# A change to a kernel

A Trainium2 kernel in Tile for eight cores. Each change is traced through the code before it is run; then its result is given, and at the end why.

## The reference

~~~python
import jax, jax.numpy as jnp
from jax import lax
import numpy as np
D_MODEL = 1024
BATCH = 1
SEQ = 256
DEPTH = 2
D_MIX = D_MODEL
SB_WIDTH = D_MIX // 2
CONV_WIDTH = D_MIX - SB_WIDTH
SB_HEAD_DIM = 64
SB_HEADS = SB_WIDTH // SB_HEAD_DIM
CONV_K = 3
Q_BLOCK = 128
D_FF = 7 * D_MODEL // 2
N_EXPERTS = 8
TOP_K = 2
D_PLE = 256
N_DENSE = (DEPTH + 1) // 2
N_MOE = DEPTH // 2
D_IN_PROJ = 3 * SB_WIDTH + 3 * CONV_WIDTH
EPS = 1e-6
kernel_name = "hybrid_stickbreak_shortconv_moe_ple"
def rmsnorm(x, g):
    xf = x.astype(jnp.float32)
    y = xf * lax.rsqrt(jnp.mean(xf * xf, axis=-1, keepdims=True) + EPS)
    return (y * g.astype(jnp.float32)).astype(x.dtype)
def stick_breaking_attention(q, k, v):
    bsz, nh, s_len, dh = q.shape
    dtype = q.dtype
    qf = q.astype(jnp.float32)
    kf = k.astype(jnp.float32)
    vf = v.astype(jnp.float32)
    scale = 1.0 / np.sqrt(dh).astype(np.float32)
    n_blocks = s_len // Q_BLOCK
    q_blocks = qf.reshape(bsz, nh, n_blocks, Q_BLOCK, dh).transpose(2, 0, 1, 3, 4)
    key_pos = jnp.arange(s_len)
    def one_block(args):
        q_blk, blk_idx = args
        z = jnp.einsum('bhqd,bhkd->bhqk', q_blk, kf) * scale
        q_pos = blk_idx * Q_BLOCK + jnp.arange(Q_BLOCK)
        causal = key_pos[None, :] < q_pos[:, None]
        log_beta = jax.nn.log_sigmoid(z)
        log_one_minus = jnp.where(causal, jax.nn.log_sigmoid(-z), 0.0)
        later = lax.cumsum(log_one_minus, axis=3, reverse=True) - log_one_minus
        weights = jnp.where(causal, jnp.exp(log_beta + later), 0.0)
        return jnp.einsum('bhqk,bhkd->bhqd', weights, vf)
    out = lax.map(one_block, (q_blocks, jnp.arange(n_blocks)))
    out = out.transpose(1, 2, 0, 3, 4).reshape(bsz, nh, s_len, dh)
    return out.astype(dtype)
def causal_depthwise_conv(u, w, bias):
    ch = u.shape[-1]
    rhs = w.reshape(CONV_K, 1, ch).astype(u.dtype)
    out = lax.conv_general_dilated(
        u, rhs, window_strides=(1,), padding=[(CONV_K - 1, 0)],
        dimension_numbers=('NWC', 'WIO', 'NWC'), feature_group_count=ch)
    return out + bias.astype(u.dtype)
def swiglu(x, w1, w3, w2):
    return (jax.nn.silu(x @ w1) * (x @ w3)) @ w2
def moe_swiglu(x, router_w, w1, w3, w2):
    bsz, s_len, d = x.shape
    xt = x.reshape(bsz * s_len, d)
    logits = (xt @ router_w).astype(jnp.float32)
    top_vals, top_idx = lax.top_k(logits, TOP_K)
    gates = jax.nn.softmax(top_vals, axis=-1)
    combine = jnp.sum(jax.nn.one_hot(top_idx, N_EXPERTS, dtype=jnp.float32)
                      * gates[..., None], axis=1).astype(x.dtype)
    out = jnp.zeros_like(xt)
    for e in range(N_EXPERTS):
        out = out + combine[:, e:e + 1] * swiglu(xt, w1[e], w3[e], w2[e])
    return out.reshape(bsz, s_len, d)
def setup_float32(seed: int = 0) -> dict:
    key = jax.random.key(0)
    ks = jax.random.split(key, 24)
    def nrm(k, shape, scale):
        return jax.random.normal(k, shape, jnp.float32) * scale
    def gain(k, shape):
        return 1.0 + 0.02 * jax.random.normal(k, shape, jnp.float32)
    return {
        "x": nrm(ks[0], (BATCH, SEQ, D_MODEL), 1.0),
        "p": nrm(ks[1], (DEPTH, BATCH, SEQ, D_PLE), 1.0),
        "mix_norm_g": gain(ks[2], (DEPTH, D_MODEL)),
        "w_in": nrm(ks[3], (DEPTH, D_MODEL, D_IN_PROJ), D_MODEL ** -0.5),
        "q_norm_g": gain(ks[4], (DEPTH, SB_HEAD_DIM)),
        "k_norm_g": gain(ks[5], (DEPTH, SB_HEAD_DIM)),
        "conv_w": nrm(ks[6], (DEPTH, CONV_K, CONV_WIDTH), CONV_K ** -0.5),
        "conv_b": nrm(ks[7], (DEPTH, CONV_WIDTH), 0.02),
        "attn_out_g": gain(ks[8], (DEPTH, SB_WIDTH)),
        "conv_out_g": gain(ks[9], (DEPTH, CONV_WIDTH)),
        "w_o": nrm(ks[10], (DEPTH, D_MIX, D_MODEL), D_MIX ** -0.5),
        "ffn_norm_g": gain(ks[11], (DEPTH, D_MODEL)),
        "dense_w1": nrm(ks[12], (N_DENSE, D_MODEL, D_FF), D_MODEL ** -0.5),
        "dense_w3": nrm(ks[13], (N_DENSE, D_MODEL, D_FF), D_MODEL ** -0.5),
        "dense_w2": nrm(ks[14], (N_DENSE, D_FF, D_MODEL), D_FF ** -0.5),
        "router_w": nrm(ks[15], (N_MOE, D_MODEL, N_EXPERTS), D_MODEL ** -0.5),
        "moe_w1": nrm(ks[16], (N_MOE, N_EXPERTS, D_MODEL, D_FF), D_MODEL ** -0.5),
        "moe_w3": nrm(ks[17], (N_MOE, N_EXPERTS, D_MODEL, D_FF), D_MODEL ** -0.5),
        "moe_w2": nrm(ks[18], (N_MOE, N_EXPERTS, D_FF, D_MODEL), D_FF ** -0.5),
        "ple_norm_g": gain(ks[19], (DEPTH, D_MODEL)),
        "ple_gate_w": nrm(ks[20], (DEPTH, D_MODEL, D_MODEL), D_MODEL ** -0.5),
        "ple_proj_w": nrm(ks[21], (DEPTH, D_PLE, D_MODEL), D_PLE ** -0.5),
    }
def reference_float32(x, p, mix_norm_g, w_in, q_norm_g, k_norm_g, conv_w, conv_b,
              attn_out_g, conv_out_g, w_o, ffn_norm_g, dense_w1, dense_w3, dense_w2,
              router_w, moe_w1, moe_w3, moe_w2, ple_norm_g, ple_gate_w, ple_proj_w):
    bsz, s_len, _ = x.shape
    h = x
    for i in range(DEPTH):
        a = rmsnorm(h, mix_norm_g[i])
        proj = a @ w_in[i]
        q, k, v = (proj[..., 0:SB_WIDTH],
                   proj[..., SB_WIDTH:2 * SB_WIDTH],
                   proj[..., 2 * SB_WIDTH:3 * SB_WIDTH])
        off = 3 * SB_WIDTH
        u, c_gate, b_gate = (proj[..., off:off + CONV_WIDTH],
                             proj[..., off + CONV_WIDTH:off + 2 * CONV_WIDTH],
                             proj[..., off + 2 * CONV_WIDTH:off + 3 * CONV_WIDTH])
        def heads(t):
            return t.reshape(bsz, s_len, SB_HEADS, SB_HEAD_DIM).transpose(0, 2, 1, 3)
        qh = rmsnorm(heads(q), q_norm_g[i])
        kh = rmsnorm(heads(k), k_norm_g[i])
        vh = heads(v)
        attn = stick_breaking_attention(qh, kh, vh)
        attn = attn.transpose(0, 2, 1, 3).reshape(bsz, s_len, SB_WIDTH)
        conv = b_gate * causal_depthwise_conv(c_gate * u, conv_w[i], conv_b[i])
        mixed = jnp.concatenate([rmsnorm(attn, attn_out_g[i]),
                                 rmsnorm(conv, conv_out_g[i])], axis=-1)
        h = h + mixed @ w_o[i]
        f = rmsnorm(h, ffn_norm_g[i])
        if i % 2 == 0:
            j = i // 2
            h = h + swiglu(f, dense_w1[j], dense_w3[j], dense_w2[j])
        else:
            j = i // 2
            h = h + moe_swiglu(f, router_w[j], moe_w1[j], moe_w3[j], moe_w2[j])
        gate = jax.nn.sigmoid(rmsnorm(h, ple_norm_g[i]) @ ple_gate_w[i])
        h = h + gate * (p[i] @ ple_proj_w[i])
    return h
_drawn_inputs = setup_float32
def setup_float32(seed=0):
    import zlib
    import numpy as np
    out = dict(_drawn_inputs(seed))
    spreads = {}
    factors = {'q_norm_g': 3.925,
     'k_norm_g': 7.594,
     'attn_out_g': 2.98,
     'conv_out_g': 2.71,
     'ple_norm_g': 29.512,
     'ffn_norm_g': 3.111}
    for name, (base, spread) in spreads.items():
        noise = np.random.default_rng([zlib.crc32(name.encode()), seed]).standard_normal(out[name].shape)
        drawn = base * np.exp(spread * noise) if base else spread * noise
        out[name] = __import__('jax').numpy.asarray(drawn.astype(out[name].dtype))
    for name, factor in factors.items():
        out[name] = (out[name] * factor).astype(out[name].dtype)
    return out
def setup_inputs():
    return {k: jnp.asarray(v).astype(jnp.bfloat16) for k, v in setup_float32(0).items()}
def reference(**inputs):
    out = reference_float32(**{k: v.astype(jnp.float32) for k, v in inputs.items()})
    return jax.tree.map(lambda v: v.astype(jnp.bfloat16), out)
~~~

## The kernel

This version passes the check below. Parts that the changes do not touch are left out, as marked.

~~~python
from concourse import mybir
import concourse.bass as bass
AX = ("core_a", "core_b", "hbm")
BF = mybir.dt.bfloat16
F16 = mybir.dt.float16
F32 = mybir.dt.float32
F32R = mybir.dt.float32r
U32 = mybir.dt.uint32
I32 = mybir.dt.int32
AF = mybir.ActivationFunctionType
ALU = mybir.AluOpType
EPS = 1e-6
# ... lines 13 to 30 left out
def kernel(tc, ins, outs):
    nc = tc.nc
    V, S, T, P = nc.vector, nc.scalar, nc.tensor, nc.gpsimd
    from contextlib import ExitStack
    with ExitStack() as es:
        cst = es.enter_context(tc.sbuf_pool(name="cst", bufs=1))
        tmp = es.enter_context(tc.sbuf_pool(name="tmp", bufs=1))
        ring = es.enter_context(tc.sbuf_pool(name="ring", bufs=NR))
        early_es = ExitStack()
        early = early_es.enter_context(tc.sbuf_pool(name="early", bufs=1))
        psp = es.enter_context(tc.psum_pool(name="psp", bufs=2))
        def pA(shape=(128, 512), dt=F32):
            return psp.tile(list(shape), dt, name="pA")
        def pB(shape=(128, 512), dt=F32):
            return psp.tile(list(shape), dt, name="pB")
        def pS(shape=(128, 512), dt=F32):
            return psp.tile(list(shape), dt, name="pS")
# ... lines 48 to 51 left out
        def table(name, after=()):
            t = S.preload_act_table_set(name)
            for a in after:
                tc.add_manual_dep(t.ins, a.ins.name, NOSYNC, reason="table")
            es.enter_context(tc.issue_after(t.ins))
        ET = mybir.EngineType
        es.enter_context(tc.manual_schedule(engines={ET.PE, ET.Activation, ET.DVE}))
        table("natural_log_exp_and_others")
        mxd = cst.tile([128, 2, 8, 128], F16, name="mxd")
        h1d = cst.tile([128, 2, 8, 128], F16, name="h1d")
# ... lines 62 to 75 stand in the diff
        def exchange(dst, src, **kw):
            s = cc.sems[semi[0]]
            semi[0] += 1
            inc = cc.remote_dma_broadcast_einops(dst, src, remote_sem=s, **kw)
            cc.wait_inc(s, inc, acquire=[dst])
        def allgather(dst, src):
            exchange(dst, src, repeat="R p f -> S p R f")
        def alltoall(dst, src):
            exchange(dst, src, rearrange="R p S f -> S p R f")
        pend = []
        mark_t = cst.tile([128, 1], F32, name="mark_t")
        def window(n):
            if not n:
                return
            trig = cc.last_trigger
            m = P.memset(mark_t[:], 0.0)
            tc.add_manual_dep(m.ins, trig.ins.name, NOSYNC, reason="window")
            for _ in range(n):
                if pend:
                    i = pend.pop(0)()
                    tc.add_manual_dep(i.ins, m.ins.name, SYNC, reason="window")
# ... lines 97 to 102 stand in the diff
        D2 = P.dma_start
        L(out=xt[:, 0, :], in_=xr[:, 0, :])
        L(out=xt[:, 1, :], in_=xr[:, 1, :])
        pid_sp = nc.sync.partition_id()
        nc.scalar.dma_start(out=G[0:16, :], in_=ins["mix_norm_g"].rearrange("l (j p) -> (l j) p", p=128))
        win = [early.tile([128, 8, 6, 64], BF, name=f"win{l}") for l in range(2)]
        def win_loads(l):
            v = ins["w_in"][l].rearrange("(j p) (s n) -> p j s n", p=128, s=6)
            return [
                (lambda slot=slot, seg=seg: L(out=win[l][:, :, slot, :], in_=v[:, :, seg, bass.ds(pid_sp * 64, 64)]))
                for slot, seg in ((0, 0), (1, 3), (2, 1), (3, 4), (4, 2), (5, 5))
            ]
        for f in win_loads(0):
            f()
        xo = early.tile([128, 2, 128], BF, name="xo")
        L(out=xo[:], in_=xr[:, :, bass.ds(pid_sp * 128, 128)])
        D2(out=G[64:66, 0:64], in_=ins["q_norm_g"][:, :])
        D2(out=G[66:68, 0:64], in_=ins["k_norm_g"][:, :])
        D2(out=G[64:70, 64:128], in_=ins["conv_w"].rearrange("l i c -> (l i) c"))
# ... lines 122 to 129 stand in the diff
            return [
                lambda: L(out=wo[l][0:64], in_=ins["w_o"][l, 0:512].rearrange("(r p) n -> p r n", p=64)),
                lambda: L(out=wo[l][64:128], in_=ins["w_o"][l, 512:1024].rearrange("(r p) n -> p r n", p=64)),
            ]
        def gw_loads(l):
            return [lambda: L(out=gw[l][:], in_=ins["ple_gate_w"][l].rearrange("(j p) n -> p j n", p=128))]
# ... lines 136 to 138 left out
        dw3 = ring.tile([128, 4096], BF, name="wk")
        dw2 = ring.tile([128, 4096], BF, name="wk")
        w1v = dw1[:, 0:3584].rearrange("p (j f) -> p j f", j=8)
        w3v = dw3[:, 0:3584].rearrange("p (j f) -> p j f", j=8)
        w2v = dw2[0:112].rearrange("p (k n) -> p k n", k=4)
        for t, nm in ((w1v, "dense_w1"), (w3v, "dense_w3")):
            v = ins[nm][0].rearrange("(j p) f -> p j f", p=128)
# ... lines 146 to 165 stand in the diff
        def moe_load(nm, g, hh):
            def go():
                if hh == 0:
                    k = len(mw)
                    mw[nm, g] = (late2[0] if NR <= k < NR + NL else ring).tile([128, 4096], BF, name="wk")
# ... lines 171 to 182 left out
        idb = cst.tile([128, 128], BF, name="idb")
        V.tensor_scalar(out=idb[:], in0=d[:], scalar1=0.0, scalar2=None, op0=ALU.is_equal)
        onb = cst.tile([128, 128], BF, name="onb")
        V.memset(onb[:], 1.0)
        epsc = cst.tile([128, 1], F32, name="epsc")
        V.memset(epsc[:], EPS)
        on32 = cst.tile([128, 64], F32, name="on32")
# ... lines 190 to 192 left out
        GT = cst.tile([128, 72], F32, name="GT")
        warm0 = pW((128, 128))
        for _ in range(14):
            T.matmul(warm0[:], onb[:], onb[:], start=True, stop=True)
        xT = early.tile([128, 2, 8, 128], F16, name="xT")
        sqx = tmp.tile([128, 2, 8, 128], BF, name="sq")
        for b in range(2):
            for h in range(2):
                hs = slice(h * 4, h * 4 + 4)
# ... lines 202 to 210 left out
        for _ in range(8):
            T.matmul(warm0[:], onb[:], onb[:], start=True, stop=True)
        idh = cst.tile([128, 128], F16, name="idh")
# ... lines 214 to 225 left out
        obd = cst.tile([128, 128], BF, name="obd")
# ... lines 227 to 229 left out
        mhalf = cst.tile([128, 2], F32, name="mhalf")
        P.memset(mhalf[:], -0.5)
        io8 = cst.tile([128, 8], F32, name="io8")
# ... lines 233 to 245 stand in the diff
                V.tensor_scalar(out=t3[:, j].bitcast(F16), in0=t3[:, j], scalar1=GT[:, col + j : col + j + 1], scalar2=None, op0=ALU.mult)
        def scale_win(l, js):
            for j in js:
                w = win[l][:, j].rearrange("p s n -> p (s n)")
                V.tensor_scalar(out=w.bitcast(F16), in0=w, scalar1=GT[:, l * 8 + j : l * 8 + j + 1], scalar2=None, op0=ALU.mult)
        def squares(src, b):
            sq = sqt[0]
            V.tensor_tensor(out=sq[:, b, 0:3], in0=src[:, b, 0:3], in1=src[:, b, 0:3], op=ALU.mult)
            S.activation(sq[:, b, 5:8], src[:, b, 5:8], AF.Square)
            V.tensor_tensor(out=sq[:, b, 3:5], in0=src[:, b, 3:5], in1=src[:, b, 3:5], op=ALU.mult)
        sqt = [None]
        def new_sq():
            sqt[0] = tmp.tile([128, 2, 8, 128], BF, name="sq")
            return sqt[0]
        JS = (0, 1, 2, 5, 6, 7, 3, 4)
        def warm(n, ps=None):
            if ps is None:
                ps = pW((128, 128))
            for _ in range(n):
                T.matmul(ps[:, 0:128], onb[:], onb[:], start=True, stop=True)
        def colsum(ps, sq, b, ones):
            for i, j in enumerate(JS):
                T.matmul(ps, ones, sq[:, b, j], start=(i == 0), stop=(i == 7))
        def rsq(out, in_, scale, lnt=None):
            t = out if lnt is None else lnt
            S.activation(t, in_, AF.Ln, bias=epsc[0 : out.shape[0]], scale=scale)
            return S.activation(out, t, AF.Exp, scale=-0.5)
        hres = [None]
        hres[0] = early.tile([128, 2, 128], F32, name="hresx")
        def own_x():
            ps = pS((128, 2, 128), BF)
# ... lines 277 to 282 stand in the diff
        hi = slice(64, 128)
        lo = slice(0, 64)
        def mix(l, hT, sq, hooks):
            w = win[l]
            for b in range(2):
                if sq is None:
                    sq = new_sq()
                if l:
                    squares(hT, b)
            def hook(name):
                for f in hooks.get(name, ()):
                    f()
            def W(m, j):
                t = w[:, j, 2 * m : 2 * m + 2, :].rearrange("p a n -> p (a n)")
                return t.bitcast(F16) if l else t
            pq = [pA((128, 2, 128)) for b in range(2)]
# ... lines 299 to 425 stand in the diff
            o = [pA((128, 128)) for b in range(2)]
            scr = pW((128, 128))
            r = early.tile([128, 2, 128], F16, name="rm")
            lnt = early.tile([128, 2, 128], F32, name="lnm")
            ms = early.tile([128, 2, 8, 128], F16, name="big")
            for b in range(2):
                squares(mxd, b)
            for f in hooks:
                f()
            for b in range(2):
                colsum(s[b][:], sq, b, obd[:])
                rsq(r[:, b], s[b][:], 1.0 / 512, lnt[:, b])
# ... lines 438 to 462 stand in the diff
            def second(k, b):
                for m in range(8):
                    T.matmul(o[b * 2 + m // 4][:, m % 4], w2v[:, k, m * 128 : m * 128 + 128], a[0:112, k, b], start=(k == 0 and m % 4 == 0), stop=(k == 3), skip_group_check=True)
# ... lines 466 to 472 stand in the diff
                V.tensor_tensor(out=u1[0:112], in0=y[0:112, 0], in1=r[0:112], op=ALU.mult)
                sg = early.tile([128, 2, 128], F32, name="sg", bufs=2)
                last[:] = [S.activation(sg[0:112], u1[0:112], AF.Silu)]
                u3 = early.tile([128, 2, 128], F32, name="u3", bufs=2)
                V.tensor_tensor(out=u3[0:112], in0=y[0:112, 1], in1=r[0:112], op=ALU.mult)
                V.tensor_tensor(out=a[0:112, f], in0=u3[0:112], in1=sg[0:112], op=ALU.mult)
                for g in hooks.get(f, ()):
# ... lines 480 to 495 stand in the diff
            for b in range(2):
                second(0, b)
            y3 = pA((128, 2, 2, 128))
            for b in range(2):
                first(3, y3, b)
            act(2, y2)
# ... lines 502 to 512 left out
        def ple_pT(l):
# ... lines 514 to 517 left out
            pT = early.tile([128, 2, 2, 128], BF, name="pT")
            V.tensor_copy(pT[:], ps[:])
            return pT
        pp0 = early.tile([128, 2, 128], F32, name="pp0")
        pp1 = cst.tile([128, 2, 128], F32, name="pp1")
        def ple_proj0():
            pT = ple_pT(0)
# ... lines 525 to 531 stand in the diff
            for b in range(2):
                for k in range(2):
                    T.matmul(ps[:, b], pT[:, k, b], pw[:, 1, k], start=(k == 0), stop=(k == 1))
            V.tensor_scalar(out=pp1[:], in0=ps[:], scalar1=0.5, scalar2=None, op0=ALU.mult)
        mix(
            0,
            xT,
# ... lines 539 to 562 stand in the diff
                3: [lambda: scale_rows(gw[0], 32)],
            }
        )
        ple_proj0()
        warm(8)
        ps = [pS((128, 128)) for b in range(2)]
        h2 = early.tile([128, 2, 128], F32, name="h2r")
        pay = tmp.tile([128, 2, 128], F16, name="hpay")
        for b in range(2):
            for j in range(8):
                T.matmul(ps[b][:], idh[:], ffd[:, b, j], start=(j == 0), stop=(j == 7))
            V.tensor_tensor(out=pay[:, b], in0=ps[b][:], in1=h1[:, b], op=ALU.add)
            allgather(h2d[:, b], pay[:, b])
        for b in range(2):
            V.tensor_tensor(out=h2[:, b], in0=ps[b][:], in1=h1[:, b], op=ALU.add)
# ... lines 578 to 620 stand in the diff
        for b in range(2):
            ps = pS((128, 128))
            lg = pB((128, 9))
            T.transpose(ps[:], hg[:, b], idf[:])
            T.matmul(lg[:, 0:8], hg[:, b], rw32[:], start=True, stop=True)
            T.matmul(lg[:, 8:9], hs[:, b], on32[:, 0:1], start=True, stop=True)
            S.copy(pay1[:, b, 0:64].bitcast(F16), ps[:])
            V.tensor_copy(pay1[:, b, 64:73], lg[:])
            allgather(tkd[:, b], pay1[:, b])
        early_es.close()
        late = es.enter_context(tc.sbuf_pool(name="late", bufs=1, reuse_waits="tile"))
        late2.append(es.enter_context(tc.sbuf_pool(name="late2", bufs=NL, reuse_waits="tile")))
        window(60)
        ps = pA((128, 2, 128))
        for b in range(2):
# ... lines 636 to 642 stand in the diff
        V.tensor_reduce(out=red[:], in_=tkd[:, :, :, 64:73].rearrange("p b r e -> p b e r"), axis=mybir.AxisListType.X, op=ALU.add)
        rt = small([128, 2], "rt")
        rsq(rt[:], red[:, :, 8], 1.0 / 1024)
        mxv = small([128, 2, 8], "mxv")
        for b in range(2):
            V.max(mxv[:, b], red[:, b, 0:8])
        mkb = small([128, 2, 8], "mkb", BF)
        V.tensor_tensor(out=mkb[:], in0=red[:, :, 0:8], in1=mxv[:, :, 1:2].broadcast_to([128, 2, 8]), op=ALU.is_ge)
        ps = pS((128, 2, 8))
# ... lines 652 to 656 left out
        V.tensor_tensor(out=sr[:], in0=mkb[:], in1=rt[:].unsqueeze(2).broadcast_to([128, 2, 8]), op=ALU.mult)
# ... lines 658 to 663 left out
        pos = small([128, 2, 8], "pos")
        V.tensor_copy(pos[:], ps[:])
        g2 = small([128, 2, 2], "g2")
# ... lines 667 to 673 stand in the diff
            for j in range(4):
                for b in range(2):
                    T.matmul(ps[:, j], tkd[:, b, q * 4 + j, 0:64].bitcast(F16), sel[:, b], start=(b == 0), stop=(b == 1))
# ... lines 677 to 683 stand in the diff
        cm = late.tile([128, 8, 2, C], F16, name="cm")
        combT = late.tile([128, 8, 2, 128], F16, name="combT")
        def down(g, h):
# ... lines 687 to 758 left out
        def finish_layer(main):
# ... lines 760 to 762 left out
            pay = tmp.tile([128, 2, 128], F16, name="hpay")
# ... lines 764 to 776 left out
            sq = new_sq()
            g = pA((128, 2, 128))
            ssq = pS((128, 2))
            r = small([128, 2], "rt")
            sg = tmp.tile([128, 2, 128], F32, name="sgp")
# ... lines 782 to 856 left out
        with tc.If(fullest > C):
            y2 = late.tile([128, 8, 2, 128], F16, name="y2")
            z2 = V.memset(y2[:], 0.0)
            for st in stores:
                tc.add_manual_dep(z2.ins, st.ins.name, SYNC, reason="the output buffer is received into again")
# ... lines 862 to 868 left out
~~~

## The check

Each version is built for the chip and then run in the instruction-level simulator with its race detector on. The run must end, and the outputs must be finite and agree with the reference within bounds. A version can fail by a data race, a semaphore race, a deadlock, NaN or inf, wrong values, a read of memory that it has not written, or a refusal by the build. The simulator fills memory that was never written with NaN and refuses most reads of bytes that still belong to an earlier tile. Tile gives a tile its slot at its first write; tiles of one tag take their slots in the order in which the code first writes them, while other ready work may be reordered; a deadlock over slots is found when the kernel is built.

## Change 1, to the kernel above

~~~diff
--- before.py
+++ after.py
@@ -62,14 +62,15 @@
         ffd = cst.tile([128, 2, 8, 128], F16, name="ffd")
         h2d = cst.tile([128, 2, 8, 128], F16, name="h2d")
         h3d = h1d
+        ssd = cst.tile([128, 8, 2], F32, name="ssd")
         tkd = cst.tile([128, 2, 8, 80], F32, name="tkd")
         yyd = ffd[:, 0]
         oud = mxd[:].bitcast(BF)
         cc = es.enter_context(
             tc.collective(
                 replica_groups=[list(range(8))],
-                shared_outs=[t[:] for t in (mxd, h1d, ffd, h2d, tkd)],
-                sems=25,
+                shared_outs=[t[:] for t in (mxd, h1d, ssd, ffd, h2d, tkd)],
+                sems=26,
             )
         )
         semi = [0]
@@ -97,6 +98,7 @@
         pid_v = nc.vector.partition_id()
         G = cst.tile([72, 128], BF, name="G")
         V.memset(G[:], 0.0)
+        G2 = cst.tile([32, 128], BF, name="G2")
         xt = early.tile([128, 2, 1024], BF, name="xt")
         xr = ins["x"][0].rearrange("(b p) d -> p b d", p=128)
         L = nc.sync.dma_start
@@ -122,8 +124,8 @@
         D2(out=G[70:72, 64:128], in_=ins["conv_b"][:, :])
         D2(out=G[48:64, 0:64], in_=ins["attn_out_g"].rearrange("l (r p) -> (l r) p", p=64))
         D2(out=G[48:64, 64:128], in_=ins["conv_out_g"].rearrange("l (r p) -> (l r) p", p=64))
-        D2(out=G[16:32, :], in_=ins["ffn_norm_g"].rearrange("l (j p) -> (l j) p", p=128))
-        D2(out=G[32:48, :], in_=ins["ple_norm_g"].rearrange("l (j p) -> (l j) p", p=128))
+        D2(out=G2[0:16, :], in_=ins["ffn_norm_g"].rearrange("l (j p) -> (l j) p", p=128))
+        D2(out=G2[16:32, :], in_=ins["ple_norm_g"].rearrange("l (j p) -> (l j) p", p=128))
         wo = [early.tile([128, 8, 128], BF, name=f"wo{l}") for l in range(2)]
         gw = [(cst if l else early).tile([128, 8, 128], BF, name=f"gw{l}") for l in range(2)]
         def wo_loads(l):
@@ -146,20 +148,16 @@
             for hh in range(2):
                 L(out=t[:, hh * 4 : hh * 4 + 4], in_=v[:, hh * 4 : hh * 4 + 4])
         v = ins["dense_w2"][0].rearrange("(k p) n -> p k n", p=112)
-        L(out=w2v[:, 0:2], in_=v[:, 0:2])
-        for f in win_loads(1)[0:3]:
-            f()
-        pend.append(lambda: L(out=w2v[:, 2:4], in_=v[:, 2:4]))
+        pend += [lambda h=h: L(out=w2v[:, h * 2 : h * 2 + 2], in_=v[:, h * 2 : h * 2 + 2]) for h in range(2)]
         pw = early.tile([128, 2, 2, 128], BF, name="pw")
         pt = early.tile([128, 2, 2, 256], BF, name="pt")
         rw = cst.tile([128, 8], BF, name="rw")
-        pend += gw_loads(0)
         def p_loads(l):
             return [
                 lambda: L(out=pw[:, l], in_=ins["ple_proj_w"][l].rearrange("(k p) n -> p k n", p=128)),
                 lambda: L(out=pt[:, l], in_=ins["p"][l, 0].rearrange("(b p) d -> p b d", p=128)),
             ]
-        pend += p_loads(0) + p_loads(1) + win_loads(1)[3:6]
+        pend += p_loads(0) + p_loads(1) + gw_loads(0) + win_loads(1)
         pend += wo_loads(1) + [lambda: L(out=rw[:], in_=ins["router_w"][0])] + gw_loads(1)
         mw = {}
         late2 = []
@@ -233,13 +231,18 @@
         P.iota(io8[:], [[1, 8]], base=0, channel_multiplier=0, allow_small_or_imprecise_dtypes=True)
         ioc = cst.tile([128, C], F16, name="ioc")
         P.iota(ioc[:], [[1, C]], base=0, channel_multiplier=0, allow_small_or_imprecise_dtypes=True)
-        gown = cst.tile([128, 1], F32, name="gown")
+        gown = cst.tile([128, 2], F32, name="gown")
         def gains():
             gps = pB((128, 72), BF)
             T.transpose(gps[:], G[:], idb[0:72, 0:72])
-            V.tensor_copy(GT[:, 16:72], gps[:, 16:72])
+            V.tensor_copy(GT[:, 48:72], gps[:, 48:72])
             V.tensor_scalar(out=GT[0:64, 64:66], in0=GT[0:64, 64:66], scalar1=0.125, scalar2=None, op0=ALU.mult)
-            V.tensor_copy(gown[:], GT[:, bass.ds(pid_v + 24, 1)])
+        def gains2():
+            gps = pB((128, 32), BF)
+            T.transpose(gps[:], G2[:], idb[0:32, 0:32])
+            V.tensor_copy(GT[:, 16:48], gps[:])
+            V.tensor_copy(gown[:, 0:1], GT[:, bass.ds(pid_v + 16, 1)])
+            V.tensor_copy(gown[:, 1:2], GT[:, bass.ds(pid_v + 24, 1)])
             V.tensor_scalar(out=GT[:, 40:48], in0=GT[:, 40:48], scalar1=16.0, scalar2=None, op0=ALU.mult)
         def scale_rows(t3, col, js=range(8)):
             for j in js:
@@ -277,6 +280,9 @@
             for b in range(2):
                 T.transpose(ps[:, b], xo[:, b], idb[:])
             S.copy(hres[0][:], ps[:])
+        hxg = early.tile([128, 2, 128], F32, name="tt")
+        def scale_x():
+            V.tensor_scalar(out=hxg[:], in0=hres[0][:], scalar1=gown[:, 0:1], scalar2=None, op0=ALU.mult)
         cu = [early.tile([128, 2 + 256], F32, name=f"cu{l}") for l in range(2)]
         for l in range(2):
             P.memset(cu[l][:, 0:2], 0.0)
@@ -299,127 +305,183 @@
             ssq = [pS((128, 128)) for b in range(2)]
             scr = pW((128, 128))
             p3 = pW((128, 2, 128))
-            sqk, v1, lnr, r, r2, pk, rq, qn, kn, z, aa, nn, ww = ([None, None] for _ in range(13))
+            sqk, v1, lnr, pk, rq, qn, kn, z, aa, nn, ww = ([None, None] for _ in range(11))
+            r = early.tile([128, 2, 128], F32, name="r")
+            r2 = early.tile([128, 2, 128], F32, name="r2")
+            ur = early.tile([128, 2, 128], F32, name="ur")
+            tt = early.tile([128, 2, 128], F32, name="tt")
+            pay = early.tile([128, 2, 128], F16, name="mpay")
+            cw = 64 + 3 * l
+            for b in range(2):
+                sqk[b] = early.tile([64, 2, 128], F32R, name=f"sqk{b}")
+                v1[b] = early.tile([64, 128], F32, name=f"v1{b}")
+                rq[b] = early.tile([64, 2, 128], F32, name=f"rq{b}")
+                lnr[b] = early.tile([128, 128], F32, name=f"lnr{b}")
+                aa[b] = early.tile([128, 2, 128], F32, name=f"aa{b}")
             def proj(b, m):
                 for j in range(8):
                     T.matmul(pq[b][:, m], W(m, j), hT[:, b, j], start=(j == 0), stop=(j == 7))
-                if m:
-                    sqk[b] = early.tile([64, 2, 128], F32R, name=f"sqk{b}")
-                    S.activation(sqk[b][:], pq[b][lo], AF.Square)
-            def sums(b):
-                colsum(ssq[b][:], sq, b, onb[:])
-                v1[b] = early.tile([64, 128], F32, name=f"v1{b}")
-                V.tensor_scalar(out=v1[b][:], in0=ssq[b][lo], scalar1=EPS / 1024, scalar2=EPS * EPS, op0=ALU.mult, op1=ALU.add)
+            def proj3(b):
+                for j in range(8):
+                    T.matmul(p3[:, b], W(2, j), hT[:, b, j], start=(j == 0), stop=(j == 7))
             def qk_sums(b):
                 pk[b] = pB((64, 2, 128))
                 T.matmul(pk[b][:], on32r[:], sqk[b][:], start=True, stop=True)
-                rq[b] = early.tile([64, 2, 128], F32, name=f"rq{b}")
-                V.scalar_tensor_tensor(out=rq[b][:], in0=pk[b][:], scalar=1.0 / 64, in1=v1[b][:].unsqueeze(1).broadcast_to([64, 2, 128]), op0=ALU.mult, op1=ALU.add)
-                rsq(rq[b][:], rq[b][:], 1.0)
-            def proj3(b):
-                for j in range(8):
-                    T.matmul(p3[:, b], W(2, j), hT[:, b, j], start=(j == 0), stop=(j == 7))
-            def token_r(b):
-                lnr[b] = early.tile([128, 128], F32, name=f"lnr{b}")
-                S.activation(lnr[b][:], ssq[b][:], AF.Ln, bias=epsc[:], scale=1.0 / 1024)
-                S.activation(r[:, b], lnr[b][:], AF.Exp, scale=-0.5)
-                S.activation(r2[hi, b], lnr[b][hi], AF.Exp, scale=-1.0)
-            def qk(b):
-                kn[b] = early.tile([64, 128], F32, name=f"kn{b}")
-                V.scalar_tensor_tensor(out=kn[b][:], in0=pq[b][lo, 1], scalar=GT[lo, 66 + l : 67 + l], in1=rq[b][:, 1], op0=ALU.mult, op1=ALU.mult)
-                qn[b] = early.tile([64, 128], F32, name=f"qn{b}")
-                V.scalar_tensor_tensor(out=qn[b][:], in0=pq[b][lo, 0], scalar=GT[lo, 64 + l : 65 + l], in1=rq[b][:, 0], op0=ALU.mult, op1=ALU.mult)
+            def logits(b):
                 z[b] = pB((128, 2, 128))
                 T.matmul(z[b][:, 0 : b + 1], idb[:], ngm[:, 1 - b : 2], start=True, stop=False)
                 for kb in range(b + 1):
                     T.matmul(z[b][:, kb], kn[kb][:], qn[b][:], start=False, stop=(kb == b))
-            r = early.tile([128, 2, 128], F32, name="r")
-            r2 = early.tile([128, 2, 128], F32, name="r2")
-            if l == 0:
-                for b in range(2):
-                    proj(b, 0)
-                sums(0)
-                for b in range(2):
-                    proj(b, 1)
-                sums(1)
-                for b in range(2):
-                    qk_sums(b)
-                hook("gains")
-            else:
-                for b in range(2):
-                    for m in range(2):
-                        proj(b, m)
-                for b in range(2):
-                    sums(b)
-                    qk_sums(b)
-            for b in range(2):
-                lnr[b] = early.tile([128, 128], F32, name=f"lnr{b}")
-                aa[b] = early.tile([128, 2, 128], F32, name=f"aa{b}")
-            S.activation(lnr[0][:], ssq[0][:], AF.Ln, bias=epsc[:], scale=1.0 / 1024)
-            proj3(0)
-            qk(0)
-            hook("dve_a")
-            proj3(1)
-            qk(1)
-            S.activation(r[:, 0], lnr[0][:], AF.Exp, scale=-0.5)
-            S.activation(aa[0][:, 0], z[0][:, 0], AF.Abs)
-            S.activation(r2[hi, 0], lnr[0][hi], AF.Exp, scale=-1.0)
-            S.activation(aa[0][:, 0], aa[0][:, 0], AF.Exp, scale=-1.0)
-            S.activation(lnr[1][:], ssq[1][:], AF.Ln, bias=epsc[:], scale=1.0 / 1024)
-            S.activation(aa[0][:, 0], aa[0][:, 0], AF.Ln, bias=1.0)
-            S.activation(aa[1][:], z[1][:], AF.Abs)
-            S.activation(r[:, 1], lnr[1][:], AF.Exp, scale=-0.5)
-            S.activation(aa[1][:], aa[1][:], AF.Exp, scale=-1.0)
-            S.activation(r2[hi, 1], lnr[1][hi], AF.Exp, scale=-1.0)
-            S.activation(aa[1][:], aa[1][:], AF.Ln, bias=1.0)
-            def soft(b):
-                nk = b + 1
-                nn[b] = early.tile([128, 2, 128], F32, name=f"nn{b}")
-                V.scalar_tensor_tensor(out=nn[b][:, 0:nk], in0=z[b][:, 0:nk], scalar=0.0, in1=aa[b][:, 0:nk], op0=ALU.max, op1=ALU.add)
+            def later(b):
                 if b:
                     T.matmul(z[b][:, 0:2], trin[:], nn[b][:], start=False, stop=False, skip_group_check=True)
                     T.matmul(z[b][:, 0], ng32[:], nn[b][:, 1], start=False, stop=True, skip_group_check=True)
                 else:
                     T.matmul(z[b][:, 0], trin[:], nn[b][:, 0], start=False, stop=True, skip_group_check=True)
+            def a_sqk(b):
+                S.activation(sqk[b][:], pq[b][lo], AF.Square)
+            def a_lnr(b):
+                S.activation(lnr[b][:], ssq[b][:], AF.Ln, bias=epsc[:], scale=1.0 / 1024)
+            def a_r(b):
+                S.activation(r[:, b], lnr[b][:], AF.Exp, scale=-0.5)
+            def a_r2(b):
+                S.activation(r2[hi, b], lnr[b][hi], AF.Exp, scale=-1.0)
+            def a_rq1(b):
+                S.activation(rq[b][:], rq[b][:], AF.Ln, bias=epsc[0:64], scale=1.0)
+            def a_rq2(b):
+                S.activation(rq[b][:], rq[b][:], AF.Exp, scale=-0.5)
+            def a_soft(b, i):
+                t = aa[b][:, 0 : b + 1]
+                if i == 0:
+                    S.activation(t, z[b][:, 0 : b + 1], AF.Abs)
+                elif i == 1:
+                    S.activation(t, t, AF.Exp, scale=-1.0)
+                else:
+                    S.activation(t, t, AF.Ln, bias=1.0)
+            def a_w(b):
                 ww[b] = early.tile([128, 2, 128], F16, name=f"ww{b}")
-                S.activation(ww[b][:, 0:nk], z[b][:, 0:nk], AF.Exp)
+                S.activation(ww[b][:, 0 : b + 1], z[b][:, 0 : b + 1], AF.Exp)
+            def d_v1(b):
+                V.tensor_scalar(out=v1[b][:], in0=ssq[b][lo], scalar1=EPS / 1024, scalar2=EPS * EPS, op0=ALU.mult, op1=ALU.add)
+            def d_rq(b):
+                V.scalar_tensor_tensor(out=rq[b][:], in0=pk[b][:], scalar=1.0 / 64, in1=v1[b][:].unsqueeze(1).broadcast_to([64, 2, 128]), op0=ALU.mult, op1=ALU.add)
+            def d_qk(b):
+                kn[b] = early.tile([64, 128], F32, name=f"kn{b}")
+                V.scalar_tensor_tensor(out=kn[b][:], in0=pq[b][lo, 1], scalar=GT[lo, 66 + l : 67 + l], in1=rq[b][:, 1], op0=ALU.mult, op1=ALU.mult)
+                qn[b] = early.tile([64, 128], F32, name=f"qn{b}")
+                V.scalar_tensor_tensor(out=qn[b][:], in0=pq[b][lo, 0], scalar=GT[lo, 64 + l : 65 + l], in1=rq[b][:, 0], op0=ALU.mult, op1=ALU.mult)
+            def d_nn(b):
+                nk = b + 1
+                nn[b] = early.tile([128, 2, 128], F32, name=f"nn{b}")
+                V.scalar_tensor_tensor(out=nn[b][:, 0:nk], in0=z[b][:, 0:nk], scalar=0.0, in1=aa[b][:, 0:nk], op0=ALU.max, op1=ALU.add)
+            def d_ur(b):
+                V.tensor_tensor(out=ur[hi, b], in0=pq[b][hi, 0], in1=r2[hi, b], op=ALU.mult)
+            def d_cu(b):
+                V.tensor_tensor(out=cu[l][hi, 2 + b * 128 : 130 + b * 128], in0=pq[b][hi, 1], in1=ur[hi, b], op=ALU.mult)
+            def d_conv(b, i):
+                c = cu[l][hi, b * 128 + 2 - i : b * 128 + 130 - i]
+                if i == 0:
+                    V.tensor_scalar(out=tt[hi, b], in0=c, scalar1=GT[hi, cw + 2 : cw + 3], scalar2=GT[hi, 70 + l : 71 + l], op0=ALU.mult, op1=ALU.add)
+                else:
+                    V.scalar_tensor_tensor(out=tt[hi, b], in0=c, scalar=GT[hi, cw + 2 - i : cw + 3 - i], in1=tt[hi, b], op0=ALU.mult, op1=ALU.add)
+            def d_pay(b):
+                V.tensor_tensor(out=pay[hi, b], in0=tt[hi, b], in1=vb[hi, b], op=ALU.mult)
+            if l == 0:
+                for b in range(2):
+                    proj(b, 0)
+                colsum(ssq[0][:], sq, 0, onb[:])
+                for b in range(2):
+                    proj(b, 1)
+                a_lnr(0)
+                a_r2(0)
+                a_sqk(0)
+                a_sqk(1)
+                d_v1(0)
+                d_ur(0)
+                d_cu(0)
+                qk_sums(0)
+                colsum(ssq[1][:], sq, 1, onb[:])
+                qk_sums(1)
+                a_r(0)
+            else:
+                proj(0, 0)
+                proj(0, 1)
+                a_sqk(0)
+                colsum(ssq[0][:], sq, 0, onb[:])
+                d_v1(0)
+                a_lnr(0)
+                qk_sums(0)
+                proj(1, 0)
+                proj(1, 1)
+                a_r2(0)
+                a_r(0)
+                d_ur(0)
+                d_cu(0)
+                a_sqk(1)
+                colsum(ssq[1][:], sq, 1, onb[:])
+                qk_sums(1)
+            for b in range(2):
+                proj3(b)
+            d_rq(0)
+            d_v1(1)
+            a_rq1(0)
+            a_lnr(1)
+            a_rq2(0)
+            d_rq(1)
+            hook("gains")
+            a_rq1(1)
+            a_r2(1)
+            a_rq2(1)
+            a_r(1)
+            warm(8, scr)
+            d_qk(0)
+            d_ur(1)
+            logits(0)
+            a_soft(0, 0)
+            a_soft(0, 1)
+            a_soft(0, 2)
+            d_qk(1)
             warm(6, scr)
-            soft(0)
-            vT = early.tile([64, 2, 128], F16, name="vT")
-            V.tensor_tensor(out=vT[:], in0=p3[lo], in1=r[lo], op=ALU.mult)
+            logits(1)
+            a_soft(1, 0)
+            a_soft(1, 1)
+            a_soft(1, 2)
+            d_cu(1)
+            d_conv(0, 0)
+            vb = early.tile([128, 2, 128], F16, name="vb")
+            V.tensor_tensor(out=vb[:], in0=p3[:], in1=r[:], op=ALU.mult)
+            d_nn(0)
+            warm(5, scr)
+            later(0)
+            a_w(0)
             pv = pS((128, 2, 64), F16)
             for b in range(2):
-                T.transpose(pv[:, b], vT[:, b], idh[lo, lo])
-            warm(5, scr)
-            ur = early.tile([128, 2, 128], F32, name="ur")
-            for b in range(2):
-                V.tensor_tensor(out=ur[hi, b], in0=pq[b][hi, 0], in1=r2[hi, b], op=ALU.mult)
-            for b in range(2):
-                V.tensor_tensor(out=cu[l][hi, 2 + b * 128 : 130 + b * 128], in0=pq[b][hi, 1], in1=ur[hi, b], op=ALU.mult)
+                T.transpose(pv[:, b], vb[lo, b], idh[lo, lo])
+            d_conv(0, 1)
             vt = early.tile([128, 2, 64], F16, name="vt")
             V.tensor_copy(vt[:], pv[:])
-            tt = early.tile([128, 256], F32, name="tt")
-            cw = 64 + 3 * l
-            pay = early.tile([128, 2, 128], F16, name="mpay")
+            d_conv(0, 2)
+            d_pay(0)
+            d_conv(1, 0)
+            d_nn(1)
+            d_conv(1, 1)
+            d_conv(1, 2)
+            d_pay(1)
             av = pS((128, 2, 128))
             def attend(b):
                 for kb in range(b + 1):
                     T.matmul(av[0:64, b], vt[:, kb], ww[b][:, kb], start=(kb == 0), stop=(kb == b))
                 S.copy(pay[lo, b], av[0:64, b])
-            V.tensor_scalar(out=tt[hi], in0=cu[l][hi, 2:258], scalar1=GT[hi, cw + 2 : cw + 3], scalar2=GT[hi, 70 + l : 71 + l], op0=ALU.mult, op1=ALU.add)
-            soft(1)
-            V.scalar_tensor_tensor(out=tt[hi], in0=cu[l][hi, 1:257], scalar=GT[hi, cw + 1 : cw + 2], in1=tt[hi], op0=ALU.mult, op1=ALU.add)
-            V.scalar_tensor_tensor(out=tt[hi], in0=cu[l][hi, 0:256], scalar=GT[hi, cw : cw + 1], in1=tt[hi], op0=ALU.mult, op1=ALU.add)
-            t3 = tt[hi].rearrange("p (b n) -> p b n", b=2)
-            V.tensor_tensor(out=t3, in0=t3, in1=r[hi], op=ALU.mult)
-            V.tensor_tensor(out=pay[hi], in0=t3, in1=p3[hi], op=ALU.mult)
+                allgather(mxd[:, b], pay[:, b])
+            warm(8, scr)
             attend(0)
-            allgather(mxd[:, 0], pay[:, 0])
+            warm(3, scr)
+            later(1)
+            a_w(1)
             warm(6, scr)
             attend(1)
-            allgather(mxd[:, 1], pay[:, 1])
             hook("end")
-            warm(24, scr)
+            warm(18, scr)
         def wo_stage(l, hooks, done):
             sq = new_sq()
             s = [pS((128, 128)) for b in range(2)]
@@ -438,25 +500,24 @@
             warm(10, scr)
             def scaled(b, h):
                 V.tensor_tensor(out=ms[:, b, h * 4 : h * 4 + 4], in0=mxd[:, b, h * 4 : h * 4 + 4], in1=r[:, b].unsqueeze(1).broadcast_to([128, 4, 128]), op=ALU.mult)
-            scaled(0, 0)
-            scaled(0, 1)
-            scaled(1, 0)
+            for b in range(2):
+                for h in range(2):
+                    scaled(b, h)
             for b in range(2):
                 for j in range(8):
                     T.matmul(o[b][:], wo[l][:, j, :].bitcast(F16), ms[:, b, j], start=(j == 0), stop=(j == 7))
                 done(b, o[b])
-                if b == 0:
-                    scaled(1, 1)
             return o
         def ffn0(hooks):
             hT = h1d
-            sq = new_sq()
-            for b in range(2):
-                squares(hT, b)
-            for f in hooks.get("start", ()):
-                f()
-            ssq = pS((128, 2, 128))
-            r = early.tile([128, 2, 128], F32, name="rf")
+            r = early.tile([128, 2, 128], F32, name="r")
+            red = tmp.tile([128, 2], F32, name="rt")
+            V.tensor_reduce(out=red[:], in_=ssd[:].rearrange("p r b -> p b r"), axis=mybir.AxisListType.X, op=ALU.add)
+            ex = rsq(red[:], red[:], 1.0 / 1024)
+            table("silu_and_others", [ex])
+            dg = early.tile([128, 2, 128], F16, name="vb")
+            for b in range(2):
+                V.tensor_scalar(out=dg[:, b], in0=idh[:], scalar1=red[:, b : b + 1], scalar2=None, op0=ALU.mult)
             a = early.tile([128, 4, 2, 128], F16, name="a0")
             o = [pW((128, 4, 128)), pW((128, 4, 128)), pB((128, 4, 128)), pB((128, 4, 128))]
             pay = early.tile([128, 2, 8, 128], F16, name="big")
@@ -466,7 +527,7 @@
             def first(f, y, b):
                 for yi, w in ((0, w1v), (1, w3v)):
                     for j in range(8):
-                        T.matmul(y[0:112, yi, b], w[:, j, f * 112 : f * 112 + 112].bitcast(F16), hT[:, b, j], start=(j == 0), stop=(j == 7))
+                        T.matmul(y[0:112, yi, b], w[:, j, f * 112 : f * 112 + 112], hT[:, b, j], start=(j == 0), stop=(j == 7))
             last = []
             def act(f, y):
                 u1 = early.tile([128, 2, 128], F32, name="u1", bufs=2)
@@ -480,16 +541,15 @@
                     g()
             y0 = pA((128, 2, 2, 128))
             first(0, y0, 0)
-            colsum(ssq[:, 0], sq, 0, onb[:])
             first(0, y0, 1)
-            colsum(ssq[:, 1], sq, 1, onb[:])
-            ex = rsq(r[:], ssq[:], 1.0 / 1024)
-            table("silu_and_others", [ex])
             y1 = pA((128, 2, 2, 128))
-            for b in range(2):
-                first(1, y1, b)
+            first(1, y1, 0)
+            pr = pS((128, 2, 128))
+            T.matmul(pr[:], onb[:], dg[:], start=True, stop=True)
+            V.tensor_copy(r[:], pr[:])
+            first(1, y1, 1)
             act(0, y0)
-            y2 = pA((128, 2, 2, 128))
+            y2 = pS((128, 2, 2, 128))
             for b in range(2):
                 first(2, y2, b)
             act(1, y1)
@@ -525,7 +585,7 @@
             ps = pS((128, 2, 128))
             for k in range(2):
                 T.matmul(ps[:], pw[:, 0, k], pT[:, k], start=(k == 0), stop=(k == 1))
-            V.tensor_scalar(out=pp0[:], in0=ps[:], scalar1=0.5, scalar2=None, op0=ALU.mult)
+            V.tensor_copy(pp0[:], ps[:])
         def ple_proj1():
             pT = ple_pT(1)
             ps = pS((128, 2, 128))
@@ -539,24 +599,28 @@
             sqx,
             {
                 "gains": [gains],
-                "dve_a": [lambda: scale_rows(wo[0], 48, range(4))],
-                "pe_a": [],
-                "end": [own_x, lambda: scale_rows(wo[0], 48, range(4, 8)), lambda: scale_rows(w1v, 16)],
+                "end": [own_x, lambda: scale_rows(wo[0], 48), gains2, scale_x],
             },
         )
-        window(6)
+        window(4)
         pay0 = tmp.tile([128, 2, 128], F16, name="hpay")
         hx = hres[0]
         def send_h1(b, o):
-            V.tensor_tensor(out=pay0[:, b], in0=o[:], in1=hx[:, b], op=ALU.add)
+            V.scalar_tensor_tensor(out=pay0[:, b], in0=o[:], scalar=gown[:, 0:1], in1=hxg[:, b], op0=ALU.mult, op1=ALU.add)
             allgather(h1d[:, b], pay0[:, b])
-        o = wo_stage(0, [lambda: scale_rows(w3v, 16, range(5))], send_h1)
+        o = wo_stage(0, [], send_h1)
         h1 = cst.tile([128, 2, 128], F32, name="h1r")
+        hs = early.tile([128, 2, 128], F32, name="ur")
+        spay = tmp.tile([128, 2], F32, name="spay")
+        ps = pS((128, 2))
         for b in range(2):
             V.tensor_tensor(out=h1[:, b], in0=o[b][:], in1=hx[:, b], op=ALU.add)
-        scale_rows(w3v, 16, range(5, 8))
-        window(15)
-        warm(24)
+            S.activation(hs[:, b], h1[:, b], AF.Square)
+            T.matmul(ps[:, b : b + 1], hs[:, b], on32[:, 0:1], start=True, stop=True)
+        V.tensor_copy(spay[:], ps[:])
+        allgather(ssd[:], spay[:])
+        window(13)
+        warm(12)
         ffn0(
             {
                 2: [lambda: scale_win(1, range(8))],
@@ -578,43 +642,54 @@
         window(3)
         warm(16)
         sq = new_sq()
-        g = pA((128, 2, 128))
-        ssq = pS((128, 2, 128))
+        g = [pA((128, 128)) for b in range(2)]
+        ssq = [pS((128, 128)) for b in range(2)]
+        r = early.tile([128, 2, 128], F32, name="r")
+        sg = tmp.tile([128, 2, 128], F32, name="sgp")
+        lnt = early.tile([128, 2, 128], F32, name="lnm")
+        h3 = early.tile([128, 2, 128], F32, name="h3r")
+        pay = tmp.tile([128, 2, 128], F16, name="hpay")
         for b in range(2):
             squares(h2d, b)
         for b in range(2):
             for j in range(8):
-                T.matmul(g[:, b], gw[0][:, j].bitcast(F16), h2d[:, b, j], start=(j == 0), stop=(j == 7))
-            colsum(ssq[:, b], sq, b, onb[:])
-        r = early.tile([128, 2, 128], F32, name="rf")
-        ex = rsq(r[:], ssq[:], 1.0 / 1024)
-        table("silu_and_others", [ex])
-        sg = tmp.tile([128, 2, 128], F32, name="sgp")
-        V.tensor_tensor(out=sg[:], in0=g[:], in1=r[:], op=ALU.mult)
-        th = S.activation(sg[:], sg[:], AF.Tanh, scale=0.5)
-        table("natural_log_exp_and_others", [th])
-        V.scalar_tensor_tensor(out=sg[:], in0=sg[:], scalar=1.0, in1=pp0[:], op0=ALU.add, op1=ALU.mult)
-        h3 = early.tile([128, 2, 128], F32, name="h3r")
-        pay = tmp.tile([128, 2, 128], F16, name="hpay")
-        for b in range(2):
-            V.tensor_tensor(out=pay[:, b], in0=sg[:, b], in1=h2[:, b], op=ALU.add)
-            allgather(h3d[:, b], pay[:, b])
+                T.matmul(g[b][:], gw[0][:, j].bitcast(F16), h2d[:, b, j], start=(j == 0), stop=(j == 7))
+            colsum(ssq[b][:], sq, b, onb[:])
+        def gate(b, i):
+            t = sg[:, b]
+            if i == 0:
+                S.activation(lnt[:, b], ssq[b][:], AF.Ln, bias=epsc[:], scale=1.0 / 1024)
+            elif i == 1:
+                S.activation(r[:, b], lnt[:, b], AF.Exp, scale=-0.5)
+                V.scalar_tensor_tensor(out=t, in0=g[b][:], scalar=-1.0, in1=r[:, b], op0=ALU.mult, op1=ALU.mult)
+            elif i == 2:
+                S.activation(t, t, AF.Exp)
+            elif i == 3:
+                S.activation(t, t, AF.Ln, bias=1.0)
+            elif i == 4:
+                S.activation(t, t, AF.Exp, scale=-1.0)
+            else:
+                V.tensor_tensor(out=t, in0=t, in1=pp0[:, b], op=ALU.mult)
+                V.tensor_tensor(out=pay[:, b], in0=t, in1=h2[:, b], op=ALU.add)
+                allgather(h3d[:, b], pay[:, b])
+        for b, i in ((0, 0), (0, 1), (0, 2), (1, 0), (0, 3), (1, 1), (0, 4), (0, 5), (1, 2), (1, 3), (1, 4), (1, 5)):
+            gate(b, i)
         V.tensor_tensor(out=h3[:], in0=sg[:], in1=h2[:], op=ALU.add)
         window(7)
         warm(20)
         ple_proj1()
         h3g = early.tile([128, 2, 128], F32, name="h3g")
-        V.tensor_scalar(out=h3g[:], in0=h3[:], scalar1=gown[:], scalar2=None, op0=ALU.mult)
-        warm(44)
+        V.tensor_scalar(out=h3g[:], in0=h3[:], scalar1=gown[:, 1:2], scalar2=None, op0=ALU.mult)
+        warm(6)
         rw32 = cst.tile([128, 8], F32, name="rw32")
         mix(1, h3d, None, {"end": [lambda: scale_rows(wo[1], 56), lambda: V.tensor_copy(rw32[:], rw[:])]})
         window(3)
-        hg = early.tile([128, 2, 128], F32, name="hg")
-        hs = early.tile([128, 2, 128], F32, name="hs")
+        hg = early.tile([128, 2, 128], F32, name="r2")
+        hs = early.tile([128, 2, 128], F32, name="ur")
         pay1 = tmp.tile([128, 2, 80], F32, name="tpay")
         P.memset(pay1[:, :, 73:80], 0.0)
         def send_tokens(b, o):
-            V.scalar_tensor_tensor(out=hg[:, b], in0=o[:], scalar=gown[:], in1=h3g[:, b], op0=ALU.mult, op1=ALU.add)
+            V.scalar_tensor_tensor(out=hg[:, b], in0=o[:], scalar=gown[:, 1:2], in1=h3g[:, b], op0=ALU.mult, op1=ALU.add)
             V.tensor_tensor(out=h1[:, b], in0=o[:], in1=h3[:, b], op=ALU.add)
             S.activation(hs[:, b], h1[:, b], AF.Square)
         wo_stage(1, [], send_tokens)
@@ -636,7 +711,7 @@
             T.transpose(ps[:, b], h1[:, b], idf[:])
         h1t = cst.tile([128, 2, 128], F32, name="h1t")
         V.tensor_copy(h1t[:], ps[:])
-        warm(40)
+        warm(30)
         def small(shape, name, dt=F32):
             return tmp.tile(list(shape), dt, name=name)
         red = small([128, 2, 9], "red")
@@ -667,7 +742,6 @@
         V.tensor_tensor(out=g2[:, :, 1], in0=mxv[:, :, 1], in1=mxv[:, :, 0], op=ALU.subtract)
         V.tensor_tensor(out=g2[:, :, 1], in0=g2[:, :, 1], in1=rt[:], op=ALU.mult)
         ex = S.activation(g2[:, :, 1], g2[:, :, 1], AF.Exp)
-        table("silu_and_others", [ex])
         X = late.tile([128, 8, C], F16, name="X")
         for q in range(2):
             ps = pB((128, 4, C))
@@ -677,7 +751,7 @@
             if q == 0:
                 V.tensor_copy(X[:, 0:4], ps[:])
             else:
-                S.copy(X[:, 4:8], ps[:])
+                table("silu_and_others", [S.copy(X[:, 4:8], ps[:])])
         A = late.tile([128, 28, C], F16, name="A")
         warm(10)
         yo = [pW((128, 4, C)), pW((128, 4, C))]
~~~

### Trace

1. Hunks in diff order.
   - New `ssd` [128,8,2] F32, added to `shared_outs`; `sems` 25 to 26.
   - New `G2` [32,128] takes the ffn and ple gains.
   - Pending loads are reordered.
   - `gown` gets two columns and `gains2` is new.
   - `hxg` is on tag "tt".
   - `mix` is rescheduled; `vb` replaces `vT`.
   - `wo_stage` scales all halves first.
   - `ffn0` takes its norm from `ssd` and uses unscaled `w1v`/`w3v`; `y2` moves to pS.
   - `pp0` loses the 0.5.
   - `send_h1` sends gain times h1, and a new allgather sends the squares; windows become 4 and 13.
   - The layer 0 gate goes from Tanh to Exp/Ln/Exp.
   - Tags "r2", "ur" and `gown[:, 1:2]` are used in layer 1.
   - The warm counts and the silu table load move.

2. Gains. `G2` has no memset, but rows 0:16 and 16:32 are both loaded, so the transpose reads 32 written rows. The result goes to `GT[:, 16:48]`: ffn at 16..31, ple at 32..47. `gown` column 0 is `GT[pid+16]` (ffn, layer 0) and column 1 is `GT[pid+24]` (ffn, layer 1). The ×16 touches 40:48 only. `gains` still writes 48:72 before `d_qk` and `d_conv`. Indices agree.

3. Pending loads. Before `ffn0` the list holds, ahead of the MoE loads, 2 (w2) + 4 (p) + 1 (gw0) + 6 (win1) + 2 (wo1) + 1 (rw) + 1 (gw1) = 17, and `window(4)` plus `window(13)` pop 17. So w2, pw, pt, gw0 and win1 are all issued, in program order, ahead of `second`, `ple_proj0`, `scale_rows(gw[0], 32)` and `scale_win(1, ...)`. Fewer MoE loads run before `late2` exists than before the change, so `late2[0]` is not indexed too soon by this.

4. PSUM tags in `mix`.
   - pB order in layer 0 is pk0, pk1, gps, z0, z1. gps needs pk0 freed, and `d_rq(0)` precedes the hook. z0 needs pk1, and `d_rq(1)` precedes it too. z1 needs gps, which `gains` copies out first.
   - pS order is ssq0, ssq1, pv, av, then `own_x`. The readers `a_lnr` and `d_v1` precede pv and av, and the `vt` copy frees pv.
   - gps in `gains2` follows `a_w(0)`, which ends z0.

   No cycle is found with PE, ACT and DVE in program order.

5. Values in `mix`. `vb` holds v·r in the low half and b·r in the high half. `d_cu(0)` fills columns 2:130 and `d_cu(1)` 130:258. For b=1, i=2, `c` is columns 128:256, right for a tap two back, with weight `cw`. `d_pay(b)` runs after the three taps and after `vb`, and both `pay` halves are written before `allgather(mxd[:, b], pay[:, b])`. The conv result agrees with the reference.

6. Shared SBUF tags. `hxg` is created before mix 0's `tt` but first written in the "end" hook, after the taps; Tile assigns the slot at that write. `dg` on "vb", `hs` on "ur" and `hg` on "r2" have equal shapes and dtypes and follow the previous tile's last reader in code order. Nothing is read after its slot passes on.

7. `ffn0`. `send_h1` forms g·o + g·hx, so `h1d` already carries the gain and the unscaled BF weights are right. A BF stationary operand with an F16 moving one already occurs in layer 0's `W` with `xT`. `hs` times `on32[:, 0:1]` gives token sums in two columns; the second `start=True` clears bits, not data, so column 0 survives. `red` is [128 tokens, 2], and ones times diag(red) puts red[n,b] on every partition: the needed `r`. pS order s0, s1, ps, pr, y2 frees ps at the `spay` copy. y3 on pA needs y0, and `act(0, y0)` is earlier. The DVE copy of pr precedes `act(0)`. One exchange is added and one semaphore. The `ssd` runs are 8 bytes per partition; whether the remote builder restricts that is not in the printed lines, and the Trainium skill does not say.

8. Layer 0 gate. The sequence is `t` = −g·r, then `S.activation(t, t, AF.Exp)`, then Ln with bias 1, then Exp with scale −1. Algebraically 1/(1+e^(−x)), and `pp0` without 0.5 matches. Both functions are in the set that was active for the preceding Ln/Exp. The question is the range of x.

   `gw[0]` is scaled by `GT[:, 32:40]`, the ple gain, which is about 29.5: `'ple_norm_g': 29.512` times a draw near 1. `ple_gate_w` has variance 1/1024 over 1024 rows and the normalised h2 has mean square 1. So x is roughly normal with deviation 29.5.

   F32 exp overflows above about 88.7, that is x below −88.7, three deviations. One-sided, that is about 0.13 percent of 256 × 1024 = 262144 gates, some 350 elements over the eight cores, and the tail runs to about −135. No clamp stands between the `scalar_tensor_tensor` and the first Exp.

9. Consequence of step 8. `sg` is an F32 tile, so exp(100), about 2.7e43, does not fit and becomes inf. Ln of inf is inf, and Exp of −inf is 0: the Trainium skill's ScalarE page gives −Inf→0 for exp. So the final gate would be 0, correct, and `pay` finite. By arithmetic the output would survive, yet inf is stored in `sg` on the way, after `i == 2`. The removed Tanh form was bounded and never produced it. A run that requires finite instruction results stops here.

10. Remaining places. g is two pA tiles and ssq two pS tiles, with `colsum` per tile; pA's earlier y tiles are done by then. `gate` (1,0) and (1,1) interleave without sharing halves. `table("silu_and_others", [S.copy(...)])` later follows the last Exp and the copy of X. These close.

11. Forecast. The synchronisation, slot and index changes hold as printed. The one fault found is the unclamped `S.activation(t, t, AF.Exp)`, whose input passes 88.7 on hundreds of elements for these inputs on every schedule. It should be met as inf on the way; the remaining doubt is whether inf that later resolves to 0 is tolerated.

Verdict before the run: it produces NaN or inf (chance of passing: 27 in 100).

### Result

The version produced NaN or inf.

~~~text
concourse.bass_interp.WorkerFailure: Worker process crashed during simulation: 1 (exit code 1), 2 (exit code 1), 3 (exit code 1), 4 (exit code 1), 5 (exit code 1), 6 (exit code 1), 7 (exit code 1), 8 (exit code 1)
Worker 1 raised bass_rust.NonfiniteError: dt.float32@sgp_972_set:[[256, 128], [1, 128]]_acted has 23 nonfinite elements, 0.140380859375%
(The other workers' errors are in this exception's `raised`, and on stderr.)
~~~

## Trying a fix

Steps 8 and 9 found this fault. Worker 1's `sgp_972_set`, pattern `[[256, 128], [1, 128]]`, is one half `sg[:, b]`; its 23 nonfinite elements are 0.14 percent of 16384, which matches the unclamped first Exp. A repair can bound that input from above before the Exp.

~~~diff
--- before.py
+++ after.py
@@ -663,4 +663,5 @@
                 S.activation(r[:, b], lnt[:, b], AF.Exp, scale=-0.5)
                 V.scalar_tensor_tensor(out=t, in0=g[b][:], scalar=-1.0, in1=r[:, b], op0=ALU.mult, op1=ALU.mult)
+                V.tensor_scalar(out=t, in0=t, scalar1=40.0, scalar2=None, op0=ALU.min)
             elif i == 2:
                 S.activation(t, t, AF.Exp)
~~~

With the input at most 40, Exp gives at most about 2.4e17, Ln(1+y) about 40, and the last Exp about 4e-18, so all three stay finite and a closed gate is off by a negligible amount. The clamp is in place on one half, adds no tile and keeps the order. Left open are later stages, which the failing run never reached: layer 1's `mix`, the routing and the moved table load. Chance of passing: 85 in 100.

The patched version passed the check.

The passing run confirms that the bounded input lets the gate finish with finite, accurate outputs, and that the later stages the forecast left open pass as well; the patched version was not run on a chip. The patch cures the range fault. It gives up no part of the change and adds one VectorE instruction per half. Gates whose true value lies below about 4e-18 are raised to that, which the check accepts.

## Why change 1 failed

The deciding rule comes from the message: an activation result with a nonfinite element stops the run, even where a later step might turn it into a finite value. The message names the tile, not the line. The first Exp is the instruction: it is the first activation here to write `sg`, the count fits its overflow threshold, and the repair that passed changes its input. Before the change, the `AF.Tanh` form never formed e^(−x).

On a chip only the checker objects, as far as the printed code shows: Ln of inf would leave inf, and the ScalarE page of the Trainium skill gives −Inf→0 for exp, the limiting gate. The Ln result for inf rests on arithmetic and the chip was not run.

The trace in hindsight. The forecast was right. Step 8 decided it, and step 9 followed it to the stored inf; both hold. Recounted: 0.13 percent of 262144 is about 346 elements, or about 22 per half tile per core, against the 23 reported. The 17 pending loads of step 3 match `window(4)` plus `window(13)`. The result settles step 9's conditional: inf on the way is not tolerated, even where it might resolve to 0. Step 9's "Ln of inf is inf" rests on arithmetic, and the surviving output that it describes was not run. Step 7's doubt about the 8-byte `ssd` runs is settled for the build and the simulator by the patched version, which keeps that exchange.

To carry over. When a sigmoid by Tanh is rewritten as Exp, Ln, Exp, estimate the argument's spread from the gains actually folded into the weights and look for a clamp before the first Exp. An F32 exp overflows beyond about 88.7 even if the final gate would be right.
